# A change to a kernel

A Trainium2 kernel in raw Bass. Each change is traced through the code before it is run; then its result is given, and at the end why.

## The inputs

From the reference program:

~~~python
D_MODEL = 1024
BATCH = 1
SEQ = 512
DEPTH = 1
NSA_HEADS = 8
NSA_KV_GROUPS = 2
NSA_HPG = NSA_HEADS // NSA_KV_GROUPS
NSA_HEAD_DIM = 64
CMP_BLOCK = 32
CMP_STRIDE = 16
CMP_HIDDEN = 256
SLC_BLOCK = 64
SLC_COUNT = 16
WINDOW = 512
Q_BLOCK = 128
ROPE_THETA = 500000.0
ROPE_DIM = NSA_HEAD_DIM // 4
RET_HEADS = 4
RET_HEAD_DIM = 128
RET_CHUNK = 128
RET_ROT_BASE = 10000.0
MLP_HIDDEN = 4 * D_MODEL
NORM_EPS = 1e-6
NEG = -1e30
BIG = 1e30
NSA_Q_W = NSA_HEADS * NSA_HEAD_DIM
NSA_KV_W = NSA_KV_GROUPS * NSA_HEAD_DIM
RET_W = RET_HEADS * RET_HEAD_DIM
IN_SIZES = (NSA_Q_W, NSA_KV_W, NSA_KV_W, NSA_KV_W, NSA_KV_W, NSA_KV_W, NSA_KV_W, 3 * NSA_HEADS,
            RET_W, RET_W, RET_W, RET_W, D_MODEL, D_MODEL)
IN_WIDTH = sum(IN_SIZES)
CHUNK = 64
HEAD_DIM = 64
FOX_HEADS = 8
DSA_HEADS = 8
IDX_HEADS = 8
IDX_DIM = 32
TOPK_MAX = 256
ROPE_FRACTION = 4
D_FF = 2816
N_SUBLAYERS = 3
FOX_WIDTH = FOX_HEADS * HEAD_DIM
DSA_WIDTH = DSA_HEADS * HEAD_DIM
D_IN = sum(IN_SIZES_2)
def setup_inputs(seed=0):
    out = dict(first_inputs(seed))
    for name, value in second_inputs(seed + 1).items():
        if name != "x":
            out[name + "_2"] = value
    return out
def setup_inputs(seed=0):
    import zlib
    import numpy as np
    out = dict(_drawn_inputs(seed))
    spreads = {}
    factors = {'norm_mix': 3.777,
     'cmp_pos_k': 8.0,
     'cmp_pos_v': 3.876,
     'norm_mlp': 3.072,
     'norm_final': 2.802,
     'ada_b_2': 3.493,
     'norm_g_2': 4.241,
     'fox_f_bias_2': 64.0,
     'fox_qk_g_2': 8.0,
     'dsa_qk_g_2': 8.0}
    for name, (base, spread) in spreads.items():
        noise = np.random.default_rng([zlib.crc32(name.encode()), seed]).standard_normal(out[name].shape)
        drawn = base * np.exp(spread * noise) if base else spread * noise
        out[name] = jnp.asarray(drawn.astype(out[name].dtype))
    for name, factor in factors.items():
        out[name] = (out[name] * factor).astype(out[name].dtype)
    return out
~~~

## The kernel

This version passes the check below. Parts that the changes do not touch are left out, as marked.

~~~python
import math
from contextlib import ExitStack
import numpy as np
import concourse.bass as bass
from concourse import mybir
F32 = mybir.dt.float32
F32R = mybir.dt.float32r
I32 = mybir.dt.int32
ALU = mybir.AluOpType
ACT = mybir.ActivationFunctionType
AX = mybir.AxisListType.X
P = 128
S = 512
NT = S // P
# ... lines 15 to 17 left out
SLOTS = 4
# ... lines 19 to 24 left out
W1 = dict(q=0, kc=512, vc=640, ks=768, vs=896, kw=1024, vw=1152, gates=1280, rq=1304, rk=1816, rv=2328, rg=2840,
          ga=3352, gb=4376)
W2 = dict(fq=0, fk=512, fv=1024, ff=1536, dq=1544, dk=2056, dv=2120, iq=2184, ik=2440, iw=2472, ga=2480, gb=3504)
MLP_H = 4096
# ... lines 29 to 40 stand in the diff
    at, n = {}, 0
    for name, count in (("nsa", 10), ("rq", 4), ("cmpk", 4), ("rk", 4), ("cmpv", 4), ("rvg", 8), ("mixb1", 12), ("mixa1", 12), ("out1", 8),
                        ("up0", 16), ("down0", 16), ("up1", 16), ("down1", 16),
                        ("f1up0", 24), ("f1down0", 12), ("f1up1", 20), ("f1down1", 10),
                        ("fox", 8), ("dsa", 11), ("mixa2", 12), ("mixb2", 12), ("out2", 8),
                        ("f2up0", 24), ("f2down0", 12), ("f2up1", 20), ("f2down1", 10)):
        at[name] = n
        n += count
    return at, n
AT, N_SLABS = weight_stream()
def proj_blocks():
    rope = lambda t, i, trig, perm, scale=1.0: ("rope", t, i, trig, perm, scale)
    nsa = [("B", W1["q"] + 128 * b, 256, True, [rope("qT", 2 * b + c, 0, C_PN, 0.125) for c in range(2)]) for b in range(2)]
# ... lines 54 to 56 left out
    rq = [("B", W1["rq"] + 256 * b, 128, False, [rope("rqT", 2 * b + c, 1, C_PR) for c in range(2)]) for b in range(2)]
    rk = [("B", W1["rk"] + 256 * b, 128, False,
# ... lines 59 to 64 left out
    dsa = [("K", W2["dk"], 0, False, [("normrope", "dkT", 0, 3, 0, C_PN), rope("ikT", 0, 1, C_PI)])]
# ... lines 66 to 68 left out
    dsa += [("A", W2["fv"] + 256 * b, 128, ("fv", 256 * b)) for b in range(2)]
    return nsa, rq, rk, rvg, fox, dsa
def plan_projection(blocks):
    chunks, per_block = [], []
    for n, b in enumerate(blocks):
        mine = []
        if b[0] in "BK":
            for c in b[4]:
                if c[0] in ("rope", "norm", "normrope"):
                    mine.append(len(chunks))
                    chunks.append(c)
        per_block.append(mine)
    turns = []
    for n in range(len(blocks) + 2):
        now = []
        if 0 <= n - 2 < len(blocks):
            now += [("perm", v) for v in per_block[n - 2] if chunks[v][0] == "normrope"]
        if 0 <= n - 1 < len(blocks):
            now += [("perm" if chunks[v][0] == "rope" else "ms", v) for v in per_block[n - 1]]
        turns.append(now)
    return chunks, turns
def mix_kernel(nc, T, out):
    with ExitStack() as ctx:
        def sem(name):
            return ctx.enter_context(nc.semaphore(name))
        base = 16512
        used = [base]
        def sb(name, shape, dt=F32, at=None):
            size = int(np.prod(shape[1:])) * 4
            if at is None:
                at = used[0]
                used[0] += (size + 31) // 32 * 32
                assert used[0] <= 229344, used[0]
            return nc.alloc_sbuf_tensor_at(name, list(shape), dt, offset=at)
# ... lines 103 to 115 left out
        rqT, rkT, qT, srg, kvT, rv = (t4(n, a) for n, a in (("rqT", 0), ("rkT", 8), ("qT", 16), ("srg", 24),
# ... lines 117 to 152 left out
        trig = sb("trig", [P, 2, 2, S])
        cst = sb("cst", [P, C_END])
# ... lines 155 to 159 left out
        st = sb("st", [P, 4, S])
        tmp = sb("tmp", [P, 4, S])
        rstd = sb("rstd", [P, S])
        gtil, gsq, gfin = sb("gtil", [P, 8]), sb("gsq", [P, 8]), sb("gfin", [P, 8])
        early, root = sb("early", [P, 8]), sb("root", [P, 6, NT])
        hidrow = rstd[:, :].rearrange("p (v n) -> p v n", v=2)
        narrowT = rstd
        Pb = sb("Pb", [P, 2, S])
        posi = sb("posi", [P, S], I32, used[0])
        PT = sb("PT", [P, 2, S])
        SQ = [Pb[:, 0, :], Pb[:, 1, :], PT[:, 0, :], PT[:, 1, :]]
# ... lines 171 to 189 left out
        BUF = dict(rqT=rqT, rkT=rkT, qT=qT, srg=srg, kvT=kvT, rv=rv, vrow=vrow, fqT=fqT, fkT=fkT, dqT=dqT, fv=fv,
                   iqT=iqT, ikT=ikT, dkT=dkT)
        ps = ctx.enter_context(nc.psum_tensor("ps", [P, 8, S], F32))
        col = lambda c, n=1: cst[:, c:c + n]
# ... lines 194 to 198 left out
        w_landed = [sem(f"w_landed{i}") for i in range(SLOTS)]
        w_hi = sem("w_hi")
        w_split = sem("w_split")
        w_used = sem("w_used")
        ld_x = [sem(f"ld_x{t}") for t in range(NT)]
        ld_rest, ld_misc = sem("ld_rest"), sem("ld_misc")
        x_summed = sem("x_summed")
        ld_cst, ld_rows, ld_pos, ld_dmat, ld_w2 =  (sem(n) for n in ("ld_cst", "ld_rows", "ld_pos",
                                                                          "ld_dmat", "ld_w2"))
        ld_wsm = sem("ld_wsm")
        wsm_hi, wsm_ready = sem("wsm_hi"), sem("wsm_ready")
        x_turned, x_ready = sem("x_turned"), sem("x_ready")
        vec_turned, vec_ready, vec_scaled = sem("vec_turned"), sem("vec_ready"), sem("vec_scaled")
        cond_sig, cond_ready = sem("cond_sig"), sem("cond_ready")
        ada_landed = [sem(f"ada_landed{i}") for i in range(ADA_SLOTS)]
        mod_added, mod_turned, mod_summed = (sem(n) for n in ("mod_added", "mod_turned", "mod_summed"))
        trig_arg, trig_ready = sem("trig_arg"), sem("trig_ready")
        n_add, n_rcp, n_all = sem("n_add"), sem("n_rcp"), sem("n_all")
        lt_sq, lt_add, lt_sum, lt_root, lt_rcp, lt_all = (sem(n) for n in ("lt_sq", "lt_add", "lt_sum", "lt_root", "lt_rcp", "lt_all"))
        gf_sq, root_ready, dn_scaled = sem("gf_sq"), sem("root_ready"), sem("dn_scaled")
        n_sq, n_sum, n_root, n_t, n_hi, h_ready = (sem(n) for n in ("n_sq", "n_sum", "n_root", "n_t", "n_hi", "h_ready"))
        dve = sem("dve_chain")
# ... lines 221 to 226 stand in the diff
            sem(n) for n in ("cm_shift", "cm_blk", "cm_sig", "cm_hid", "cm_turn", "cm_hidT", "cm_out", "cm_done"))
        f_z, f_e, f_l, f_scan, f_copied, f_hi, f_ready = (sem(n) for n in ("f_z", "f_e", "f_l", "f_scan",
                                                                            "f_copied", "f_hi", "f_ready"))
        ix_mm, ix_relu, ix_acc = sem("ix_mm"), sem("ix_relu"), sem("ix_acc")
        mx_ready, ix_sel = sem("mx_ready"), sem("ix_sel")
        dn_done = sem("dn_done")
        up_mm, up_relu, up_t, up_hi, up_ready = (sem(n) for n in ("up_mm", "up_relu", "up_t", "up_hi", "up_ready"))
        ff_g, ff_u, ff_sig, ff_m1, ff_m2, ff_hi, ff_ready = (sem(n) for n in ("ff_g", "ff_u", "ff_sig", "ff_m1", "ff_m2",
                                                                              "ff_hi", "ff_ready"))
        y_turned, y_ready, y_stored = sem("y_turned"), sem("y_ready"), sem("y_stored")
        BL = dict(zip(("nsa", "rq", "rk", "rvg", "fox", "dsa"), proj_blocks()))
        PLAN = {name: plan_projection(b) for name, b in BL.items()}
        G0, P0, R0, SL0 = {}, {}, {}, {}
        g = p = r = sl = 0
        n_out = {"A": 4, "G": 2, "B": 2, "K": 6}
        for name, blocks in BL.items():
# ... lines 243 to 249 left out
        post_event, last_event = {}, {}
# ... lines 251 to 259 left out
        for name in BL:
            for v in range(len(PLAN[name][0])):
                SLOT_FREE[name, v] = slot_event.get(v % 4, -1) + 1
# ... lines 263 to 265 left out
        for name in BL:
            for turn in PLAN[name][1]:
                for kind, v in turn:
                    if kind == "ms":
# ... lines 270 to 275 stand in the diff
        for name, blocks in BL.items():
            g, s = G0[name], AT[name]
            for b in blocks:
                s += {"A": 2, "B": 2, "K": 1, "G": 0}[b[0]]
                for x in range(n_out[b[0]]):
                    if b[0] != "G" and x == {"A": 3, "B": 1, "K": 3}[b[0]]:
# ... lines 282 to 293 left out
        SHIFT = {3: mod[:, 0:8], 4: mod[:, 24:32], 5: mod[:, 48:56]}
# ... lines 295 to 311 left out
        SELECTED = [0, 0, 4, 12, 20, 27, 34, 40, 46, 57, 68, 78, 88, 96, 102, 102, 102, 102, 102]
        at_qk, at_max, at_exp, at_nrm, at_tr, at_pt, at_pv, at_hi, at_done = (
            {ph: sem(f"{ph}_{w}") for ph in ("nsa", "fd")} for w in ("qk", "max", "exp", "nrm", "tr", "pt", "pv", "hi", "done"))
# ... lines 315 to 332 left out
        def _(sp):
            def load(s, src, after=None):
                slot = AT_SLOT(s)
# ... lines 336 to 340 left out
                if len(src.shape) == 4:
                    for g in range(2):
                        dst = raw[:, slot, :].rearrange("p (k g n) -> p k g n", k=src.shape[1], g=2)[:, :, g, :]
                        sp.dma_start(dst, src[:, :, g, :]).then_inc(w_landed[slot], 16)
                    return
                for a in (0, 64):
                    dst = raw[a:a + 64, slot, :]
                    if len(src.shape) == 3:
                        dst = dst.rearrange("p (k n) -> p k n", k=src.shape[1])
# ... lines 350 to 370 left out
            def load_rows(name, w, k0):
                s0 = AT[name]
                K = DOWN_K[name]
# ... lines 374 to 450 left out
        def _(pool):
            def low(s, i=None):
                slot = s % SLOTS
# ... lines 454 to 483 left out
        def _(pe):
# ... lines 485 to 497 left out
            def norm(n):
# ... lines 499 to 515 left out
            def idle(n, count):
# ... lines 517 to 519 left out
                hi, _ = slab(s, 8)
# ... lines 521 to 527 left out
            def spread(n, bank):
                for t in range(NT):
                    mm = pe.matmul(ps[:, bank, t * P:t * P + P], root[:, n, t:t + 1].broadcast_to([P, P]), ident,
# ... lines 531 to 534 left out
                token_sums(LATE[e][7], 6, True, True).then_inc(lt_sum, 1)
            def late_spread(e):
                pe.wait_ge(lt_rcp, e + 1)
                spread(1 + e, 7).then_inc(lt_all, 1)
# ... lines 539 to 550 stand in the diff
                for n in range(len(blocks) + 2):
                    if n < len(blocks):
                        b = blocks[n]
                        if b[0] == "B":
# ... lines 555 to 590 left out
                        elif b[0] == "G":
# ... lines 592 to 597 left out
                            pe.wait_ge(pj_ev, g + 1)
# ... lines 599 to 604 left out
                        else:
# ... lines 606 to 618 left out
                            pe.wait_ge(pj_ev, g)
                            for rowsrc in (dkrow, ikrow):
                                bk = bank(g)
                                for t in range(NT):
                                    mm = pe.transpose(ps[:, bk, t * P:t * P + P], rowsrc[:, t, :], ident)
                                mm.then_inc(pj_mm, 1)
# ... lines 625 to 647 stand in the diff
            def retention():
                def pv(x):
                    h, j = x // NT, x % NT
# ... lines 651 to 653 left out
                    pe.matmul(ps[:, 3 + h % 2, j * P:S], rv[:, j, h * P:h * P + P], tmp[:, x % 4, 0:S - j * P],
                              start=j == 0, stop=j == NT - 1).then_inc(rt_pv, 1)
                pe.wait_ge(pj_dve, PEND["rvg"])
                pe.wait_ge(pj_ev, GEND["rvg"])
# ... lines 658 to 666 left out
                    if x % NT == 2 and 6 <= x:
                        head_sum(x // NT - 1)
            def compress_hidden(kv):
# ... lines 670 to 675 stand in the diff
                    hi, lo = slab(s)
                    for k in range(4):
                        kk = 4 * q + k
# ... lines 679 to 681 left out
            def compress_out():
                pe.wait_ge(cm_hid, 2)
                pe.wait_ge(ld_w2, 32)
                pe.wait_ge(pj_dve, PEND["rvg"])
                for kv in range(2):
                    for hc in range(2):
                        at = (2 * kv + hc) * 64
# ... lines 689 to 743 left out
            def nsa_attention():
# ... lines 745 to 754 left out
                def turn(u, j):
# ... lines 756 to 842 left out
            def fd_attention():
                def score_pair(u, p):
                    kind, i, cc = UNITS2[u]
# ... lines 846 to 863 left out
                def turn(u, j):
# ... lines 865 to 874 left out
                def values(u, j):
                    kind, i, cc = UNITS2[u]
# ... lines 877 to 959 left out
            def up(h):
                s0, u0 = AT[f"up{h}"], 16 * h
                def blocks(i, first=False, before=()):
                    for b in range(2):
                        for q in range(2):
# ... lines 965 to 969 left out
                            for x in range(8):
                                opening = first and h == 0 and b == 0
                                c, k = (x % 2, x // 2) if opening else (x // 4, x % 4)
                                ch, kk = 2 * b + c, 4 * q + k
# ... lines 974 to 986 left out
                turn = lambda b: lambda: turn_modulation(b)
                turns = ({2: {1: turn(0)}, 3: {0: lambda: late_sum(0), 3: lambda: (turn_modulation(1), late_spread(0))}},
# ... lines 989 to 991 left out
            def ffn_up(f, h, hn):
# ... lines 993 to 995 left out
                def blocks(i, first=False, before=()):
# ... lines 997 to 1020 left out
                if f == 0 and h == 0:
                    turn = lambda b: lambda: turn_modulation(b)
                    turns = {0: {3: turn(5)}, 1: {3: turn(6)}, 3: {0: lambda: late_sum(1), 3: turn(7)},
# ... lines 1024 to 1097 left out
        def _(sc):
            def high(s, i=None, per=SLOTS):
                if i is None and s >= N_SLABS:
                    return
                slot = s % SLOTS
# ... lines 1103 to 1122 left out
            def norm(n, late=()):
# ... lines 1124 to 1159 left out
                for m in range(KD):
# ... lines 1161 to 1163 left out
                    if n in SHIFT:
                        sc.activation(hhi[:, m, :], st[:, 2 + m % 2, :], ACT.Identity,
                                      bias=SHIFT[n][:, m:m + 1]).then_inc(n_hi, 1)
                    else:
                        sc.activation(hhi[:, m, :], st[:, 2 + m % 2, :], ACT.Copy).then_inc(n_hi, 1)
            def plain_highs(n, late):
                for m in range(KD):
                    sc.wait_ge(x_ready, X_BEFORE_NORM[n] + m + 1)
                    sc.activation(hhi[:, m, :], xT[:, m, :], ACT.Identity, scale=GAIN[n][:, m:m + 1]).then_inc(n_hi, 1)
                for s in late:
                    high(s)
# ... lines 1175 to 1188 stand in the diff
                            sc.wait_ge(pj_ev, GEND["fox"])
                            sc.activation(ikrow.rearrange("p t (a d) -> p t a d", a=4),
                                          rowS[:, :, 8:40].unsqueeze(2).broadcast_to([P, NT, 4, 32]), ACT.Copy)
                            for t in range(NT):
                                sc.wait_ge(*OUT_DONE[g])
                                sc.activation(dvrow[:, t, :], ps[:, g % 4, 64:128], ACT.Copy)
                                sc.activation(dkrow[:, t, :].rearrange("p (a d) -> p a d", a=2),
                                              ps[:, g % 4, 0:64].unsqueeze(1).broadcast_to([P, 2, 64]), ACT.Copy)\
                                  .then_inc(pj_ev, 1)
                                g += 1
                        for c in (b[4] if b[0] in "BK" else ()):
                            sc.wait_ge(*OUT_DONE[g])
                            o = ps[:, g % 4, :]
                            if c[0] == "copy":
                                sc.activation(BUF[c[1]][:, c[2], :], o, ACT.Copy).then_inc(pj_ev, 1)
# ... lines 1204 to 1209 stand in the diff
                            else:
                                if SLOT_FREE[name, v]:
                                    sc.wait_ge(pj_dve, SLOT_FREE[name, v])
                                scale = c[5] if c[0] == "rope" else 1.0
                                a = sc.activation(st[:, v % 4, :], o, ACT.Copy, scale=scale)
                                if c[0] != "rope":
                                    if msq >= 4:
                                        sc.wait_ge(pj_dve, MS_EVENT[msq - 4] + 1)
# ... lines 1218 to 1223 stand in the diff
                            for t in range(NT):
                                sc.wait_ge(*OUT_DONE[g])
                                sc.activation(BUF[b[3][0]][:, t, b[3][1]:b[3][1] + 256], ps[:, g % 4, 0:256], ACT.Copy)\
                                  .then_inc(pj_ev, 1)
                                g += 1
                        if b[0] == "G":
                            w = b[1]
                            sc.wait_ge(*OUT_DONE[g])
                            sc.activation(narrowT[0:w, :], ps[0:w, g % 4, :], ACT.Copy).then_inc(pj_ev, 1)
                            sc.wait_ge(*OUT_DONE[g + 1])
                            rows_of = ps[:, (g + 1) % 4, 0:NT * w].rearrange("p (t n) -> p t n", t=NT)
                            if b[2] == "gates":
                                sc.activation(gates[:, :, :], rows_of, ACT.Sigmoid).then_inc(pj_ev, 1)
# ... lines 1237 to 1248 stand in the diff
                            s += 1
            def retention_high(h):
                sc.wait_ge(rt_o, h + 1)
                sc.activation(O1["b"][0][:, h, :], rkT[:, h, :], ACT.Copy).then_inc(rt_hi, 1)
            def retention():
                for h in range(4):
                    sc.wait_ge(rt_pv, 4 * h + 4)
                    sc.activation(rkT[:, h, :], ps[:, 3 + h % 2, :], ACT.Copy)
                    sc.activation(SQ[h], ps[:, 3 + h % 2, :], ACT.Square).then_inc(rt_ev, 1)
                    sc.wait_ge(rt_sum, h + 1)
                    sc.activation(SQ[h], ps[:, 3 + h % 2, :], ACT.Sqrt, bias=col(C_EPS)).then_inc(rt_root, 1)
            def shift_dmas(kv):
# ... lines 1261 to 1264 left out
            def nsa_attention():
                def exponentials(u, p):
                    for g in range(2):
                        h = 2 * p + g
                        x = 4 * u + h
                        sc.wait_ge(at_max["nsa"], x + 1)
                        if u >= 3 and h == 0:
                            sc.wait_ge(at_tr["nsa"], TURNS1[u - 2])
                        sc.activation(P3[u % 3][:, h, 0:WIDTH1[u]], ps[:, x % 3, 0:WIDTH1[u]], ACT.Exp, scale=-1.0,
                                      bias=nmax[:, u % 4, h:h + 1], accum_out=ssum[:, u % 4, h:h + 1]).then_inc(at_exp["nsa"], 1)
                def copy_turned(u, j):
                    t, nk = TURNS1[u] + j, min(P, WIDTH1[u])
                    sc.wait_ge(at_tr["nsa"], t + 1)
                    if t >= 4:
                        sc.wait_ge(at_pv["nsa"], t - 3)
                    else:
                        sc.wait_ge(rt_m, t + 1)
                    sc.activation(SQ[t % 4][0:nk, :], ps[0:nk, 3 + t % 2, :], ACT.Copy).then_inc(at_pt["nsa"], 1)
# ... lines 1283 to 1324 left out
            def fd_attention():
                def exponentials(u, p):
                    n = BLOCKS2[u] * P
                    for g in range(2):
# ... lines 1329 to 1333 left out
                        sc.activation(P3[u % 3][:, h, 0:n], ps[:, x % 3, 0:n], ACT.Exp, scale=-1.0,
                                      bias=nmax[:, u % 4, h:h + 1], accum_out=ssum[:, u % 4, h:h + 1]).then_inc(at_exp["fd"], 1)
# ... lines 1336 to 1421 left out
            def ffn_up(f, h):
                u0 = 22 * f + 12 * h
                def chunks(i, units=(0, 0)):
                    at = lambda c, k: i * 2 + (u0 + c + k)
# ... lines 1426 to 1466 left out
            with nc.allow_non_contiguous_dma(reason="9 narrow columns"):
                sc.dma_start(cst[:, C_MISC:C_END], T["consts"][:, C_MISC:C_END]).then_inc(ld_misc, 16)
            vectors = [(V_MIX, T["norm_mix"][0]), (V_MLP, T["norm_mlp"][0]), (V_FINAL, T["norm_final"]),
                       (V_G2, T["norm_g_2"][0].rearrange("s d -> (s d)")), (V_C, T["c_2"][0]), (V_ADAB, T["ada_b_2"][0])]
            for at, v in vectors:
                n = v.shape[0] // P
                sc.dma_start(rows[at:at + n, 0:P], v.rearrange("(r p) -> r p", p=P)).then_inc(ld_rows, 16)
            for at, v in ((V2_PEK, T["cmp_pos_k"][0]), (V2_PEV, T["cmp_pos_v"][0])):
                sc.dma_start(rows[at:at + CMP_S, P:2 * P], v.rearrange("(s l) d -> s (l d)", l=2)).then_inc(ld_rows, 16)
            for at, v in ((V2_FQ, T["fox_qk_g_2"][0]), (V2_DQ, T["dsa_qk_g_2"][0])):
                for half in range(2):
                    sc.dma_start(rows[at:at + 2, P + 64 * half:P + 64 * half + 64], v).then_inc(ld_rows, 16)
            sc.dma_start(foxb[:, :], T["fox_f_bias_2"][0].rearrange("(h a) -> h a", a=1)).then_inc(ld_rows, 16)
            sc.dma_start(posi[:, :], T["positions"].broadcast_to([P, S])).then_inc(ld_pos, 16)
            sc.dma_start(cst[:, C_HD128:C_MISC], T["consts"][:, C_HD128:C_MISC]).then_inc(ld_rest, 16)
# ... lines 1482 to 1494 left out
                        sc.wait_ge(mod_added, u - ADA_SLOTS + 1)
                    sc.dma_start(ada_slot(u), ada[k * P:(k + 1) * P, b * D:(b + 1) * D])\
                      .then_inc(ada_landed[u % ADA_SLOTS], 16)
# ... lines 1498 to 1504 stand in the diff
                    high(AT[name] + SLOTS + q)
                sc.wait_ge(w_used, AT[name] + 4)
                sc.activation(hidrow[0:62, kv, :], ps[0:62, 0, 0:256], ACT.Sigmoid).then_inc(cm_sig, 1)
            projection("nsa", {2: lambda: [sines((tb, 0)) for tb in range(2)]})
            sc.wait_ge(pj_dve, PEND["nsa"])
            sc.wait_ge(pj_ev, GEND["nsa"])
            shift_dmas(0)
            projection("rq")
# ... lines 1513 to 1523 left out
            sc.wait_ge(pj_ev, GEND["nsa"])
# ... lines 1525 to 1561 left out
        def _(v_):
            ve = v_
            chain = [0]
            def link(ins):
                chain[0] += 1
                ins.then_inc(dve, 1)
                ve.wait_ge(dve, chain[0])
# ... lines 1569 to 1572 left out
            def norm(n):
# ... lines 1574 to 1600 left out
            def add_squares(n, m):
# ... lines 1602 to 1605 left out
                ve.tensor_tensor(SQUARES[m], SQUARES[m - 1], SQUARES[m], ALU.add).then_inc(n_add, 1)
# ... lines 1607 to 1610 left out
            def late_add(e, m):
# ... lines 1612 to 1614 left out
                ve.tensor_tensor(LATE[e][m], LATE[e][m - 1], LATE[e][m], ALU.add).then_inc(lt_add, 1)
            def late_root(e):
# ... lines 1617 to 1621 left out
                ve.reciprocal(root[:, 1 + e, :], root[:, 1 + e, :]).then_inc(lt_rcp, 1)
# ... lines 1623 to 1627 left out
            def trig_tables(b):
                ve.wait_ge(ld_pos, 16 * (b + 1))
                ve.wait_ge(ld_misc, 16)
# ... lines 1631 to 1636 stand in the diff
                for tb in range(2):
                    link(ve.tensor_scalar(ang, posf, col(C_INV + 2 * b + tb), None, ALU.mult))
                    for f in range(2):
                        r = trig[:, tb, f, :]
                        link(ve.tensor_scalar(k, ang, 1 / (2 * math.pi), 0.25 if f == 0 else 0.0, ALU.mult, ALU.add))
                        link(ve.tensor_scalar(k, k, MAGIC, MAGIC, ALU.add, ALU.subtract))
                        link(ve.scalar_tensor_tensor(out=r, in0=k, scalar=-c1, in1=ang, op0=ALU.mult, op1=ALU.add))
                        link(ve.scalar_tensor_tensor(out=r, in0=k, scalar=-c2, in1=r, op0=ALU.mult, op1=ALU.add))
                        link(ve.scalar_tensor_tensor(out=r, in0=k, scalar=-c3, in1=r, op0=ALU.mult, op1=ALU.add))
                        link(ve.tensor_scalar(r, r, math.pi / 2 if f == 0 else 0.0, 3.1415925, ALU.add, ALU.min))
                        ve.tensor_scalar(r, r, -3.1415925, None, ALU.max).then_inc(trig_arg, 1)
            def projection(name, table_base, hooks={}):
# ... lines 1649 to 1668 stand in the diff
                            r = SQ[root % 4]
                            ve.wait_ge(pj_root, root + 1)
                            link(ve.reciprocal(r, r))
                            dst = BUF[c[1]][:, c[2], :] if c[0] == "norm" else st[:, v % 4, :]
                            gc = QKG[c[3]]
                            ve.scalar_tensor_tensor(out=dst, in0=st[:, v % 4, :], scalar=vec2[:, gc:gc + 1], in1=r,
# ... lines 1675 to 1692 stand in the diff
                x = 0
                for h in range(4):
                    for j in range(NT):
# ... lines 1696 to 1699 left out
                        ve.tensor_tensor(tmp[:, x % 4, 0:n], ps[:, x % 3, 0:n], dmat[:, h, 0:n], ALU.mult).then_inc(rt_sd, 1)
                        x += 1
                retention_root(0)
            def retention_root(h):
                ve.wait_ge(rt_root, h + 1)
                ve.reciprocal(SQ[h], SQ[h]).then_inc(rt_rcp, 1)
            def compress_blocks(kv):
                ve.wait_ge(cm_shift, 64 * (kv + 1))
# ... lines 1708 to 1719 left out
            def compress_hidden(kv):
                ve.wait_ge(cm_sig, kv + 1)
                ve.tensor_tensor(hidrow[0:62, kv, :], ps[0:62, 0, 0:256], hidrow[0:62, kv, :], ALU.mult).then_inc(cm_hid, 1)
# ... lines 1723 to 1801 left out
            def fd_attention():
                def maxima(u, p):
                    for g in range(2):
# ... lines 1805 to 1808 left out
                        kind, i, cc = UNITS2[u]
# ... lines 1810 to 1839 left out
                for r in range(n + 2):
                    if r >= 4 and r % 2 == 0:
                        outputs(r // 2 - 2)
                    half = (SELECTED[r] + SELECTED[r + 1]) // 2
# ... lines 1844 to 1880 left out
            def index_sums(u):
# ... lines 1882 to 1885 left out
                for a, h in enumerate(heads):
# ... lines 1887 to 1889 left out
                    else:
                        ve.wait_ge(ix_acc, SUMS[u] + a)
                        ins = ve.scalar_tensor_tensor(out=w, in0=r, scalar=iw, in1=w, op0=ALU.mult, op1=ALU.add)
# ... lines 1893 to 1926 left out
            def modulation(start, end):
                for u in range(start, end):
# ... lines 1929 to 1935 left out
                    else:
                        ve.wait_ge(mod_added, u)
                        ins = ve.scalar_tensor_tensor(out=total, in0=w, scalar=c, in1=total, op0=ALU.mult, op1=ALU.add)
# ... lines 1939 to 1957 left out
            def up(h):
                counts, unit = ((MOD_UP0, 0), (MOD_UP1, 32))[h]
                sums = ({8: 0, 15: 1}, {2: 2, 6: 3, 15: 4})[h]
                for n in range(16):
                    c, at = n % 4, 16 * h + n + 1
# ... lines 1963 to 1979 left out
            def ffn_up(f, h):
                u0 = 22 * f + 12 * h
                def chunks(i, first=False):
                    at = lambda c: i * 2 + (u0 + c + 1)
# ... lines 1984 to 2074 left out
            norm(5)
            ffn(1, mod[:, 64:72])
def constants():
    c = np.zeros((P, C_END), np.float32)
    r = np.arange(P)
    c[:, C_ID:C_ID + P] = np.eye(P)
# ... lines 2081 to 2094 stand in the diff
        t = i * P + r
        end = 16 * np.arange(N_CMP) + 31
        c[:, C_CMP + 32 * i:C_CMP + 32 * i + N_CMP] = np.where(end[None, :] <= t[:, None], 0.0, NEG)
        c[:, C_AV + i] = t >= 31
    f32 = np.float32
    def inverse(base, rot):
        return np.exp(f32(-math.log(base)) * np.arange(rot // 2, dtype=f32) * f32(2.0) / f32(rot))
    def inverse2(rot):
        return (500000.0 ** (-np.arange(0, rot, 2, dtype=f32) / f32(rot)).astype(np.float64)).astype(f32)
    for n, (inv, width) in enumerate(((inverse(500000.0, 16), 64), (inverse(10000.0, 128), 128), (inverse2(16), 64),
                                      (inverse2(8), 32))):
        half = len(inv)
# ... lines 2107 to 2134 left out
~~~

## The check

Each version is built for the chip and then run in the instruction-level simulator with its race detector on. The run must end, and the outputs must be finite and agree with the reference within bounds. A version can fail by a data race, a semaphore race, a deadlock, NaN or inf, wrong values, a read of memory that it has not written, or a refusal by the build. The simulator fills memory that was never written with NaN and refuses most reads of bytes that still belong to an earlier tile. The race detector takes semaphore waits and drains, with what follows from them, as order. Queue order serves between TensorE's matmuls and transposes, except in the row-tile case below; on another engine it does not order a compute instruction's write after an earlier compute instruction's read, whatever the distance. It also counts as data races, when nothing orders them, two engines on one PSUM bank and 32-partition quadrant, reads included; two matmuls from different row tiles of one tiling mode into one bank and quadrant; and two Pool instructions in which different Q7 cores both read or both write the same 16 partitions, the cores being counted from each operand's start partition. A wait on an engine's compute instruction covers its earlier compute instructions. Most reads of SBUF or PSUM bytes last written under another tensor's name are refused, padding included.

## Change 1, to the kernel above

~~~diff
--- before.py
+++ after.py
@@ -29,12 +29,15 @@
 FFN_H = 2816
 N_CMP = (S - 32) // 16 + 1
 CMP_S = 16
-C_ID, C_MEAN, C_HD128, C_HD64, C_PN, C_PR, C_PI, C_CAUSAL, C_ADM, C_CMP, C_MISC = [i * P for i in range(11)]
+C_ID, C_MEAN, C_HD128, C_HD64, C_CAUSAL, C_ADM, C_CMP, C_MISC = [i * P for i in range(8)]
 C_AV = C_MISC
 C_INV = C_MISC + NT
 C_EPS = C_INV + 4
 C_EPS2 = C_EPS + 1
-C_END = C_EPS2 + 1
+C_SIGN = C_EPS2 + 1
+C_END = C_SIGN + 3
+C_PN, C_PR, C_PI = range(3)
+ROTATED = {C_PN: (64, 16), C_PR: (128, 128), C_PI: (32, 8)}
 V_MIX, V_MLP, V_FINAL, V_G2, V_C, V_ADAB = 0, 8, 16, 24, 48, 56
 V2_PEK, V2_PEV, V2_FQ, V2_FK, V2_DQ, V2_DK, V2_N = 0, 16, 32, 33, 34, 35, 36
 def weight_stream():
@@ -221,6 +224,8 @@
         act = sem("act_chain")
         pj_mm, pj_ev, pj_post, pj_root, pj_dve, pj_silu = (sem(n) for n in ("pj_mm", "pj_ev", "pj_post", "pj_root",
                                                                              "pj_dve", "pj_silu"))
+        rot_clear, pj_cos = sem("rot_clear"), sem("pj_cos")
+        rot_landed = [sem(f"rot_landed{i}") for i in range(6)]
         rt_qk, rt_sd, rt_pv, rt_ev, rt_sum, rt_root, rt_rcp, rt_m, rt_o, rt_hi, rt_done = (
             sem(n) for n in ("rt_qk", "rt_sd", "rt_pv", "rt_ev", "rt_sum", "rt_root", "rt_rcp", "rt_m", "rt_o", "rt_hi", "rt_done"))
         cm_shift, cm_blk, cm_sig, cm_hid, cm_turn, cm_hidT, cm_out, cm_done = (
@@ -270,6 +275,36 @@
                         n_ms[name, v] = len(MS_EVENT)
                         MS_EVENT[len(MS_EVENT)] = post_event[name, kind, v]
         post_ms = lambda name, v: n_ms[name, v]
+        ROT_SLOT, ROT_LANDED, ROT_FREE = {}, {}, {}
+        landed, taken, ropes = {}, {}, {}
+        for name in BL:
+            ring = [SQ[0], SQ[1], SQ[2], SQ[3]] if name in ("nsa", "rq", "rk") else [tmp[:, 0, :], tmp[:, 1, :]]
+            kind_of = "sq" if len(ring) == 4 else "tmp"
+            for turn in PLAN[name][1]:
+                for kind, v in turn:
+                    if kind == "perm":
+                        c = PLAN[name][0][v]
+                        slot = ropes.get(kind_of, 0) % len(ring)
+                        ropes[kind_of] = ropes.get(kind_of, 0) + 1
+                        at = slot if kind_of == "sq" else 4 + slot
+                        width, rot = ROTATED[c[4] if c[0] == "rope" else c[5]]
+                        landed[at] = landed.get(at, 0) + 16 * 2 * (P // width)
+                        ROT_SLOT[name, v] = (at, ring[slot])
+                        ROT_LANDED[name, v] = landed[at]
+                        ROT_FREE[name, v] = taken.get(at, 0)
+                        taken[at] = post_event[name, "perm", v] + 1
+        COS, COS_OF, COS_END = {}, {}, {}
+        n_cos = 0
+        for name, blocks in BL.items():
+            g, v = G0[name], 0
+            for b in blocks:
+                for c, ch in enumerate(b[4] if b[0] in "BK" else ()):
+                    if ch[0] == "rope":
+                        n_cos += 1
+                        COS[g + n_out[b[0]] - len(b[4]) + c] = COS_OF[name, v] = n_cos
+                    v += ch[0] in ("rope", "norm", "normrope")
+                g += n_out[b[0]]
+            COS_END[name] = n_cos
         N_ROW_DMAS = 13
         OUT_DONE = {}
         mm = 0
@@ -539,12 +574,13 @@
             def projection(name, hn):
                 chunks, turns = PLAN[name]
                 s, g = AT[name], G0[name]
-                p, v = P0[name], 0
                 out_of = []
                 blocks = BL[name]
                 def bank(x):
                     if x >= 4:
                         pe.wait_ge(pj_ev, x - 3)
+                    if x - 4 in COS:
+                        pe.wait_ge(pj_cos, COS[x - 4])
                     if name in after_compress and x < G0[name] + 4 and x % 4 == 0:
                         pe.wait_ge(cm_hid, after_compress[name])
                     return x % 4
@@ -625,23 +661,13 @@
                                 out_of.append(g)
                                 g += 1
                     for kind, v in turns[n]:
-                        c = chunks[v]
-                        if p >= 4:
-                            pe.wait_ge(pj_dve, p - 3)
                         if kind == "ms":
                             pe.wait_ge(pj_ev, out_of[v] + 1)
                             m = post_ms(name, v)
-                            pe.matmul(ps[:, 4 + p % 4, :], cst[:, C_HD64:C_HD64 + P], SQ[m % 4], start=True, stop=True)\
+                            if m >= 4:
+                                pe.wait_ge(pj_root, m - 3)
+                            pe.matmul(ps[:, 4 + m % 4, :], cst[:, C_HD64:C_HD64 + P], SQ[m % 4], start=True, stop=True)\
                               .then_inc(pj_post, 1)
-                        else:
-                            if c[0] == "rope":
-                                pe.wait_ge(pj_ev, out_of[v] + 1)
-                            else:
-                                pe.wait_ge(pj_dve, post_event[name, "ms", v] + 1)
-                            perm = c[4] if c[0] == "rope" else c[5]
-                            pe.matmul(ps[:, 4 + p % 4, :], cst[:, perm:perm + P], st[:, v % 4, :], start=True, stop=True)\
-                              .then_inc(pj_post, 1)
-                        p += 1
             def head_sum(h):
                 pe.wait_ge(rt_ev, h + 1)
                 pe.matmul(ps[:, 3 + h % 2, :], cst[:, C_HD128:C_HD128 + P], SQ[h], start=True, stop=True).then_inc(rt_sum, 1)
@@ -670,6 +696,7 @@
                 name = ("cmpk", "cmpv")[kv]
                 pe.wait_ge(cm_blk, kv + 1)
                 pe.wait_ge(pj_ev, GEND[("rq", "rk")[kv]])
+                pe.wait_ge(pj_cos, COS_END[("rq", "rk")[kv]])
                 for q in range(4):
                     s = AT[name] + q
                     pe.wait_ge(w_split, s + 1)
@@ -1175,14 +1202,29 @@
             def late_squares(e, m0, m1):
                 for m in range(m0, m1):
                     sc.activation(LATE[e][m], xT[:, m, :], ACT.Square).then_inc(lt_sq, 1)
+            def fetch_halves(name, v, kind):
+                width, rot = ROTATED[kind]
+                at, dst = ROT_SLOT[name, v]
+                sc.wait_ge(rot_clear, 1)
+                if ROT_FREE[name, v]:
+                    sc.wait_ge(pj_dve, ROT_FREE[name, v])
+                for h in range(P // width):
+                    for a, b in ((0, rot // 2), (rot // 2, 0)):
+                        r0 = h * width
+                        sc.dma_start(dst[r0 + a:r0 + a + rot // 2], st[r0 + b:r0 + b + rot // 2, v % 4, :])\
+                          .then_inc(rot_landed[at], 16)
             def projection(name, hooks={}):
                 chunks, turns = PLAN[name]
                 s = AT[name]
-                g, v, x, root, silu, p = G0[name], 0, 0, R0[name], SL0[name], P0[name]
+                g, v, root, silu, copied = G0[name], 0, R0[name], SL0[name], {}
                 msq = R0[name]
                 for n in range(len(BL[name]) + 2):
                     if n in hooks:
                         hooks[n]()
+                    for kind, u in turns[n]:
+                        if kind == "perm" and chunks[u][0] == "normrope":
+                            sc.wait_ge(pj_dve, post_event[name, "ms", u] + 1)
+                            fetch_halves(name, u, chunks[u][5])
                     if n < len(BL[name]):
                         b = BL[name][n]
                         if b[0] == "K":
@@ -1204,6 +1246,8 @@
                             elif c[0] == "silu":
                                 if silu - 2 >= SL0[name]:
                                     sc.wait_ge(pj_silu, silu - 1)
+                                elif silu == SL0[name]:
+                                    sc.wait_ge(pj_dve, P0[name])
                                 sc.activation(Pb[:, silu % 2, :], o, ACT.Copy)
                                 sc.activation(PT[:, silu % 2, :], o, ACT.Sigmoid).then_inc(pj_ev, 1)
                                 silu += 1
@@ -1218,6 +1262,10 @@
                                     a = sc.activation(SQ[msq % 4], o, ACT.Square)
                                     msq += 1
                                 a.then_inc(pj_ev, 1)
+                                copied[v] = g
+                                if c[0] == "rope" and name != "dsa":
+                                    sc.wait_ge(pj_ev, g + 1)
+                                    fetch_halves(name, v, c[4])
                                 v += 1
                             g += 1
                         if b[0] == "A":
@@ -1237,12 +1285,15 @@
                             else:
                                 sc.activation(rowS[:, :, :], rows_of, ACT.Copy).then_inc(pj_ev, 1)
                             g += 2
-                    for kind, _ in turns[n]:
+                    for kind, u in turns[n]:
                         if kind == "ms":
-                            sc.wait_ge(pj_post, p + 1)
-                            sc.activation(SQ[root % 4], ps[:, 4 + p % 4, :], ACT.Sqrt, bias=col(C_EPS)).then_inc(pj_root, 1)
+                            m = post_ms(name, u)
+                            sc.wait_ge(pj_post, m + 1)
+                            sc.activation(SQ[root % 4], ps[:, 4 + m % 4, :], ACT.Sqrt, bias=col(C_EPS)).then_inc(pj_root, 1)
                             root += 1
-                        p += 1
+                        elif chunks[u][0] == "rope" and name == "dsa":
+                            sc.wait_ge(pj_ev, copied[u] + 1)
+                            fetch_halves(name, u, chunks[u][4])
                     if n < len(BL[name]):
                         for _ in range({"A": 2, "B": 2, "K": 1, "G": 0}[BL[name][n][0]]):
                             high(s + SLOTS)
@@ -1498,7 +1549,9 @@
             def sines(table):
                 for f in range(2):
                     sc.wait_ge(trig_arg, 4 * table[1] + 2 * table[0] + f + 1)
-                    sc.activation(trig[:, table[0], f, :], trig[:, table[0], f, :], ACT.Sin).then_inc(trig_ready, 1)
+                    kind = C_PN if table[0] == 0 else (C_PR, C_PI)[table[1]]
+                    sc.activation(trig[:, table[0], f, :], trig[:, table[0], f, :], ACT.Sin,
+                                  scale=col(C_SIGN + kind) if f else 1.0).then_inc(trig_ready, 1)
             def compress_sigmoids(kv):
                 name = ("cmpk", "cmpv")[kv]
                 for q in range(4):
@@ -1631,6 +1684,9 @@
                 if b == 1:
                     ve.wait_ge(ff_ready, 12)
                 link(ve.tensor_copy(posf, posi[:, :]))
+                if b == 0:
+                    ve.memset(Pb[:, :, :], 0.0)
+                    ve.memset(PT[:, :, :], 0.0).then_inc(rot_clear, 1)
                 c1, c2 = 6.28125, 1.934051513671875e-03
                 c3 = 2 * math.pi - c1 - c2
                 ang, k = tmp[:, 0, :], tmp[:, 1, :]
@@ -1649,20 +1705,19 @@
                 chunks, turns = PLAN[name]
                 p, root, silu = P0[name], R0[name], SL0[name]
                 g = G0[name]
-                first_perm = [True]
+                def rotate(v):
+                    c = chunks[v]
+                    at, r = ROT_SLOT[name, v]
+                    tb = c[3] if c[0] == "rope" else c[4]
+                    dst = BUF[c[1]][:, c[2], :]
+                    if c[0] == "normrope":
+                        link(ve.tensor_tensor(dst, st[:, v % 4, :], trig[:, tb, 0, :], ALU.mult))
+                    ve.wait_ge(rot_landed[at], ROT_LANDED[name, v])
+                    link(ve.tensor_tensor(r, r, trig[:, tb, 1, :], ALU.mult))
+                    ve.tensor_tensor(dst, dst, r, ALU.add).then_inc(pj_dve, 1)
                 for n in range(len(BL[name]) + 2):
                     if n in hooks:
                         hooks[n]()
-                    if n < len(BL[name]):
-                        b = BL[name][n]
-                        if b[0] == "B":
-                            for c in range(2):
-                                if b[4][c][0] == "silu":
-                                    ve.wait_ge(pj_ev, g + c + 1)
-                                    ve.tensor_tensor(srg[:, b[4][c][2], :], Pb[:, silu % 2, :], PT[:, silu % 2, :],
-                                                     ALU.mult).then_inc(pj_silu, 1)
-                                    silu += 1
-                        g += n_out[b[0]]
                     for kind, v in turns[n]:
                         c = chunks[v]
                         if kind == "ms":
@@ -1675,18 +1730,28 @@
                                                     op0=ALU.mult, op1=ALU.mult).then_inc(pj_dve, 1)
                             root += 1
                         else:
-                            if first_perm[0]:
+                            if c[0] == "normrope":
+                                ve.wait_ge(pj_dve, post_event[name, "ms", v] + 1)
+                            else:
+                                ve.wait_ge(pj_cos, COS_OF[name, v])
+                            rotate(v)
+                        p += 1
+                    if n < len(BL[name]):
+                        b = BL[name][n]
+                        for c, ch in enumerate(b[4] if b[0] in "BK" else ()):
+                            x = g + n_out[b[0]] - len(b[4]) + c
+                            if ch[0] == "silu":
+                                ve.wait_ge(pj_ev, x + 1)
+                                ve.tensor_tensor(srg[:, ch[2], :], Pb[:, silu % 2, :], PT[:, silu % 2, :],
+                                                 ALU.mult).then_inc(pj_silu, 1)
+                                silu += 1
+                            elif ch[0] == "rope":
                                 ve.wait_ge(trig_ready, table_base + 4)
-                                first_perm[0] = False
-                            tb = c[3] if c[0] == "rope" else c[4]
-                            ve.wait_ge(pj_post, p + 1)
-                            if p >= 1:
-                                ve.wait_ge(pj_dve, p)
-                            link(ve.tensor_tensor(tmp[:, 0, :], st[:, v % 4, :], trig[:, tb, 0, :], ALU.mult))
-                            link(ve.tensor_tensor(tmp[:, 1, :], ps[:, 4 + p % 4, :], trig[:, tb, 1, :], ALU.mult))
-                            ve.tensor_tensor(BUF[c[1]][:, c[2], :], tmp[:, 0, :], tmp[:, 1, :], ALU.add)\
-                              .then_inc(pj_dve, 1)
-                        p += 1
+                                ve.wait_ge(pj_ev, x + 1)
+                                ve.scalar_tensor_tensor(out=BUF[ch[1]][:, ch[2], :], in0=ps[:, x % 4, :],
+                                                        scalar=ch[5], in1=trig[:, ch[3], 0, :],
+                                                        op0=ALU.mult, op1=ALU.mult).then_inc(pj_cos, 1)
+                        g += n_out[b[0]]
             def retention():
                 ve.wait_ge(pj_silu, 4)
                 ve.wait_ge(ld_dmat, 16)
@@ -2081,14 +2146,8 @@
     c[:, C_MEAN:C_MEAN + P] = 1.0 / D
     c[:, C_HD128:C_HD128 + P] = 1.0 / 128
     c[:, C_HD64:C_HD64 + P] = (r[:, None] // 64 == r[None, :] // 64) / 64.0
-    for at, width, rot in ((C_PN, 64, 16), (C_PR, 128, 128), (C_PI, 32, 8)):
-        half = rot // 2
-        for m in range(P):
-            d = m % width
-            if d < half:
-                c[m + half, at + m] = -1.0
-            elif d < rot:
-                c[m - half, at + m] = 1.0
+    for kind, (width, rot) in ROTATED.items():
+        c[:, C_SIGN + kind] = np.where(r % width < rot // 2, -1.0, 1.0)
     c[:, C_CAUSAL:C_CAUSAL + P] = np.where(r[None, :] <= r[:, None], 0.0, NEG)
     c[:, C_ADM:C_ADM + P] = np.where(r[None, :] // 64 <= r[:, None] // 64, 0.0, NEG)
     for i in range(NT):
~~~

### Trace

1. Hunks in order.
 - Constants: three permutation blocks leave `cst`; `C_SIGN` adds 3 columns; `ROTATED` is new.
 - Semaphores: `rot_clear`, `pj_cos`, `rot_landed[0..5]`.
 - Tables: `ROT_SLOT/LANDED/FREE`, `COS/COS_OF/COS_END`.
 - PE: `bank` also waits `pj_cos`; the perm matmuls go; the ms matmul uses bank 4+m%4 behind `pj_root`; `compress_hidden` waits `pj_cos`.
 - ACT: `fetch_halves` DMAs from `st` to `SQ` or `tmp`; a first-silu wait; new ms indexing; signed sines.
 - DVE: memsets of `Pb` and `PT`; `rotate`; the cosine product read from PSUM; silu now after the turn.
 - `constants()`: sign columns.

2. Is the arithmetic the same? Before, row m with d<half took -in[m+half], and the next half took +in[m-half]. Now `(0, rot//2), (rot//2, 0)` copies rows b to rows a, which is the swap. The sign sits in the sine: `scale=col(C_SIGN + kind) if f`, and sin(-x) = -sin(x). The argument stays within ±3.1415925. Table (tb,b) maps to kinds PN,PR for b=0 and PN,PI for b=1, matching widths 64,128,64,32 in `constants()`. The ACT copy to `st` carries `scale`, and the cosine product has `scalar=ch[5]`, so both terms get 0.125. For normrope, c[4]=0 is the table and c[5]=C_PN the kind. These agree.

3. Are the sign columns loaded? `C_MISC` is now 896, and the load `C_MISC:C_END` contains `C_SIGN`. DVE waits `ld_misc` 16 before `trig_arg`, and ACT waits `trig_arg`, so that load is covered. A [P,1] fp32 scale pointer is legal on ScalarE.

4. Rows that no DMA writes. For PN, rows 16..63 of each 64 stay as they were. In nsa the ring is `SQ`, cleared by `memset(Pb)` and `memset(PT)`; `fetch_halves` waits `rot_clear` 1, and one DVE increment covers both memsets. rq and rk rotate all 128 rows. In dsa the ring is `tmp[:,0]` and `tmp[:,1]`, uncleared, but `trig_tables(1)` writes both in full as `ang` and `k`. Old finite values times a sine of zero give zero if the hidden inverse frequencies are zero there, which pass-through dimensions require. Later finite writes to `tmp` would not change this.

5. Does the memset destroy `posi`? `posi` lies at `used[0]`, the start of `PT`. `link(ve.tensor_copy(posf, posi))` waits for completion before the memset, so that read is safe. `posf` is defined in left-out lines. If it lay in `Pb` or `PT`, the memset would zero the positions. No printed line says so.

6. ACT to DMA to DVE order, nsa v=0. ACT copies to st[0] and increments `pj_ev`, then waits `pj_ev, g+1`. Four DMAs add 64 to `rot_landed[0]`; the table gives 16*2*(128//64)=64. DVE waits 64, multiplies in place under `link`, then adds. `pj_cos` was awaited before `rotate`, so the add sees the cosine product. v=4 uses slot 0: `ROT_FREE` is v=0's event + 1, and that `pj_dve` follows the landed wait. The next increments to `rot_landed[0]` are therefore ordered after the wait on it. Reuse of st[0] waits the `pj_dve` event through `SLOT_FREE`, which covers the DMA's read as well.

7. PSUM. Cosine reads bank x%4 after `pj_ev, x+1`, so ACT has finished with it. PE overwrites with x+4 after both `pj_ev` and `pj_cos, COS[x]`. K has n_out 6 and 2 chunks, so x=g+4 and g+5, the same as ACT's g after four rows. Compression in bank 0 waits `COS_END` of rq and rk. Retention waits `pj_dve, PEND["rvg"]`, and every rk rotation follows its cosine on DVE. One tensor input is in PSUM and one in SBUF, which is legal.

8. ms matmuls. `pj_post` now counts only these, and ACT waits m+1. Bank 4+m%4 is reused after `pj_root, m-3`, meaning the square root of m-4 has read it. `SQ[m%4]` keeps the `MS_EVENT` wait. Fox's first bank changes, but its matmul still follows `pj_ev` of its own output. No conflicting user of banks 4 to 7 is visible at that point.

9. Can nsa deadlock? DVE at n=0 waits `trig_ready` 4, which ACT supplies in its n=2 hook. ACT at n=0 and n=1 handles v=0..3 with `ROT_FREE` 0 and no slot wait. PE may stall at x=4 on `pj_cos`, but ACT's hook runs before it needs x=4. ACT's v=4 then needs rotation 0, which DVE does in turn 1. It proceeds provided `trig_tables(0)` precedes DVE's n=0; that call is left out.

10. dsa with K first: turn 1 is ms0, perm1; turn 2 starts with perm0. Slots: perm1 gets 4, perm0 gets 5. ACT turn 1 does the ms0 root, then fetch 1; DVE does ms0, then rotates 1. ACT turn 2 first waits ms0's event and fetches 0, DVE rotates 0 at once, and v=4's slot wait in block 2 is met. With two later normropes and two ropes in one turn, the ropes wait for rotations whose halves were fetched at the turn's start. The last turn issues no fetches. No cycle appears. The `tmp` writes are ordered with `trig_tables(1)` if the sines of b=1 precede; that place is left out.

11. rk. DVE now needs rk's first outputs at n=0, where it formerly had no work. PE may hold the first output of block 1, which DVE needs at n=1, on `cm_hid` through `after_compress`. If DVE's `compress_hidden(0)` were a hook at n=2 or later of rk, this would hang. The DVE call sites are left out, and nothing printed places it there.

12. Silu writes `Pb[:,0]` and `PT[:,0]`, which were ring slots. `elif silu == SL0[name]` waits `pj_dve, P0[name]`, so all rk rotations are done. Index 1 follows on the same engine after that wait. DVE's moved silu product meets empty rotation turns in rvg. `pj_silu` order is unchanged.

13. Weighing. Values, counts, slot reuse and PSUM order close in the printed lines. The riskiest new access is the half-swap DMA into `SQ` and `tmp`; `ROT_FREE` on `pj_dve` and the `rot_landed` wait close it. What remains is hidden: where `posf` lives, other users of `Pb`/`PT`/`tmp`, and DVE hook positions that the earlier cosine wait could turn into a hang. The forecast is a pass.

Verdict before the run: it passes the check (chance of passing: 66 in 100).

### Result

The version passed the check. It also gave the right result on a Trainium2 chip.

## Why change 1 passed

A near version deadlocked:

~~~text
DeadlockException: Deadlock detected!
simulate(): machine quiescent with 13 timeline(s) still parked — deadlock:
  Core 0: ACT waits for DVE, DVE waits for ACT.
  The program has branches, so an instruction said to be still to come may never run.
  Core 0: ACT is stuck at I-12067 (Activation, kernel.py:1254): pj_dve (Sem160) is 25 and must be >= 28. DVE I-14751 (TensorScalarPtr, kernel.py:1728) would add 1, but comes 1 instruction after I-14749, where DVE is stuck; 10 more instructions would add to it.
[cut]
~~~

From that version to this one:

~~~diff
--- before.py
+++ after.py
@@ -85,8 +85,8 @@
     for n in range(len(blocks) + 2):
         now = []
+        if 0 <= n - 2 < len(blocks):
+            now += [("perm", v) for v in per_block[n - 2] if chunks[v][0] == "normrope"]
         if 0 <= n - 1 < len(blocks):
             now += [("perm" if chunks[v][0] == "rope" else "ms", v) for v in per_block[n - 1]]
-        if 0 <= n - 2 < len(blocks):
-            now += [("perm", v) for v in per_block[n - 2] if chunks[v][0] == "normrope"]
         turns.append(now)
     return chunks, turns
@@ -1222,4 +1222,8 @@
                     if n in hooks:
                         hooks[n]()
+                    for kind, u in turns[n]:
+                        if kind == "perm" and chunks[u][0] == "normrope":
+                            sc.wait_ge(pj_dve, post_event[name, "ms", u] + 1)
+                            fetch_halves(name, u, chunks[u][5])
                     if n < len(BL[name]):
                         b = BL[name][n]
@@ -1288,8 +1292,5 @@
                             sc.activation(SQ[root % 4], ps[:, 4 + m % 4, :], ACT.Sqrt, bias=col(C_EPS)).then_inc(pj_root, 1)
                             root += 1
-                        elif chunks[u][0] == "normrope":
-                            sc.wait_ge(pj_dve, post_event[name, "ms", u] + 1)
-                            fetch_halves(name, u, chunks[u][5])
-                        elif name == "dsa":
+                        elif chunks[u][0] == "rope" and name == "dsa":
                             sc.wait_ge(pj_ev, copied[u] + 1)
                             fetch_halves(name, u, chunks[u][4])
~~~

The dsa projection is the tightest place. Its block K comes first, with `normrope` chunk 0 and `rope` chunk 1. Block 1 then holds chunks 2 and 3, and block 2 begins with chunk 4, which reuses `st` slot 0. Before that copy ACT waits `SLOT_FREE` on `pj_dve`, that is, for the rotation of chunk 0, planned for turn 2.

In the near version turn 2 ran ms2, ms3, perm0. DVE's ms2 needs `pj_root`, raised by ACT's `Sqrt` after block 2's copies, while ACT's copy of chunk 4 needs perm0. From 25, ms2, ms3 and perm0 give 26, 27 and 28, exactly the missing value in "25 and must be >= 28". The message places DVE one instruction before a TensorScalarPtr that adds 1. This is likely the reciprocal behind `pj_root` and the scaled product of ms2; the message does not print DVE's wait.

Two edits remove the cycle, and by the code both are needed. `plan_projection` puts perm0 first, and ACT fetches its halves ahead of block 2's copies, behind `post_event[name, "ms", u] + 1`, which turn 1 satisfies. With only the plan changed, DVE would wait on `rot_landed` for a fetch placed behind ACT's blocked copy (not run). The deciding rule comes from the code: each engine's waits run in its own program order.

The trace in hindsight. The forecast was right. Step 10 decided it: "turn 2 starts with perm0", and "ACT turn 2 first waits ms0's event and fetches 0", so that "v=4's slot wait in block 2 is met". That is the cycle in which the near version stopped. Its slots recount correctly, 4 for perm1 and 5 for perm0. Steps 5, 9, 10 and 11 left open where `posf` lies, when `trig_tables(0)` and the second sines run, and where the DVE compression calls stand, all in left-out lines. The pass shows that these places cause no failure in the simulator, and the chip run gave right values.

To carry over. When a software-pipelined projection gains a fetch issued by the engine that also fills the reused slots, check on both engines that the step freeing a slot, fetch included, comes before the copy that waits for it and before any step that needs that engine's later work.
